# A change to a kernel

A Trainium2 kernel in raw Bass. Each change is traced through the code before it is run; then its result is given, and at the end why.

## The inputs

From the reference program:

~~~python
D_MODEL = 2048
BATCH = 1
SEQ = 256
DEPTH = 1
N_HEADS = 16
QK_NOPE_DIM = 128
QK_ROPE_DIM = 64
QK_HEAD_DIM = QK_NOPE_DIM + QK_ROPE_DIM
V_HEAD_DIM = 128
Q_LORA_RANK = 512
KV_LORA_RANK = 512
ROPE_THETA = 10000.0
Q_BLOCK = 128
POOL_WINDOWS = (2, 4, 8, 16)
POOL_GROUPS = 4
POOL_GROUP_DIM = D_MODEL // 8
POOL_WIDTH = POOL_GROUPS * POOL_GROUP_DIM
N_BRANCHES = 2
D_FF = (8 * D_MODEL + 3 * 256 - 1) // (3 * 256) * 256
EPS = 1e-6
IN_SPLITS = (Q_LORA_RANK, KV_LORA_RANK, QK_ROPE_DIM, POOL_WIDTH, N_BRANCHES * D_MODEL)
D_IN = sum(IN_SPLITS)
CHUNK = 64
SB_HEADS = 8
SB_HEAD_DIM = 128
SB_WIDTH = SB_HEADS * SB_HEAD_DIM
SGU_GROUPS = 8
SGU_GROUP_DIM = 128
SGU_WIDTH = SGU_GROUPS * SGU_GROUP_DIM
SGU_LEN = 128
D_FF_2 = 4 * D_MODEL
IN_COLS = 3 * SB_WIDTH + 2 * SGU_WIDTH + 2 * D_MODEL
_drawn_inputs = setup_inputs
def setup_inputs(seed=0):
    out = dict(first_inputs(seed))
    for name, value in second_inputs(seed + 1).items():
        if name != "x":
            out[name + "_2"] = value
    return out
def setup_inputs(seed=0):
    import zlib
    import numpy as np
    out = dict(_drawn_inputs(seed))
    spreads = {}
    factors = {'attn_norm_g': 4.413,
     'b_gate': 8.0,
     'q_a_norm_g': 8.0,
     'kv_a_norm_g': 8.0,
     'q_norm_g': 8.0,
     'k_norm_g': 8.0,
     'pool_scale': 14.532,
     'ffn_norm_g': 12.816,
     'g_q_2': 200.0,
     'g_k_2': 200.0,
     'sgu_ln_g_2': 38.384,
     'sgu_ln_b_2': 200.0,
     'b_spatial_2': 31.616,
     'g_mix_2': 5.24,
     'g_ff_2': 8.0}
    for name, (base, spread) in spreads.items():
        noise = np.random.default_rng([zlib.crc32(name.encode()), seed]).standard_normal(out[name].shape)
        drawn = base * np.exp(spread * noise) if base else spread * noise
        out[name] = __import__('jax').numpy.asarray(drawn.astype(out[name].dtype))
    for name, factor in factors.items():
        out[name] = (out[name] * factor).astype(out[name].dtype)
    return out
~~~

## The kernel

This version passes the check below. Parts that the changes do not touch are left out, as marked.

~~~python
import numpy as np
import concourse.bass as bass
from concourse import mybir
F32 = mybir.dt.float32
F32R = mybir.dt.float32r
I32 = mybir.dt.int32
ALU = mybir.AluOpType
ACT = mybir.ActivationFunctionType
AX = mybir.AxisListType
P = 128
TOK = 2
S = TOK * P
D = 2048
KC = D // P
N = 512
EPS = 1e-6
Q_RANK, KV_RANK, ROPE, POOL = 512, 512, 64, 1024
NOPE, VDIM, HEADS = 128, 128, 16
# ... lines 19 to 26 left out
PAIRS = HEADS // 2
SM_SCALE = QK ** -0.5
SB = 1024
SB_HEADS = 8
# ... lines 31 to 38 left out
RAW = 4
SPLIT = 4
LEAD = 4
LO_CREDIT = 2 * RAW
# ... lines 43 to 48 stand in the diff
TWO_PI = 2 * np.pi
PI_1 = 6.28125
# ... lines 51 to 77 left out
class At:
    def __init__(self, name, i=0):
        gran = panel = 0
# ... lines 81 to 91 left out
    def gran(self, p, k=0):
        return self.i * self.per + (self.gran0 + self.starts[p] + k)
    def slot(self, p, k=0):
        return (self.gran0 + self.starts[p] + k) % SPLIT
# ... lines 96 to 103 left out
    def pair(self, p):
        return (self.panel0 + p) % 2
def two_blocks(nc, x, positions, attn_norm_g, w_in, b_gate, q_a_norm_g, w_q_b, kv_a_norm_g, w_kv_b,
# ... lines 107 to 117 left out
    xres = place("xres", [P, TOK, D])
# ... lines 119 to 121 left out
    w_hi = place("w_hi", [P, SPLIT, 2, N], F32R)
    w_lo = place("w_lo", [P, SPLIT, 2, N], F32R)
    mix = place("mix", [P, TOK, 2 * D])
    act_t = place("act_t", [P, KC, S])
    low_at = at_byte[0]
    low_hi = place("low_hi", [P, 8, S], F32R)
    low_lo = place("low_lo", [P, 8, S], F32R)
    qk_t = place("qk_t", [P, 16, S], offset=low_at)
# ... lines 130 to 140 left out
    def part(start, *shape):
        size = int(np.prod(shape))
        ap = arena[:, start:start + size]
        if len(shape) == 2:
            return ap.rearrange("p (a b) -> p a b", a=shape[0])
        if len(shape) == 3:
            return ap.rearrange("p (a b c) -> p a b c", a=shape[0], b=shape[1])
        return ap
# ... lines 149 to 174 left out
    turn_out = part(5120, 4, 4 * TOK, 32)
# ... lines 176 to 178 left out
    turn_t = [turn_out, part(3072, 4, 4 * TOK, 32)]
# ... lines 180 to 182 left out
    vb = part(4096, TOK, SB)
    z_neg = part(0, 384)
# ... lines 185 to 191 stand in the diff
    qk_sq = mix[:, 1, D + 1024:2 * D].rearrange("p (a b) -> p a b", a=TOK)
    ln_g, ln_b = mix[:, 0, 0:SGU], mix[:, 0, SGU:2 * SGU]
    ws_raw = mix[:, 1, 0:1024].rearrange("p (g j) -> p g j", g=GROUPS)
    ws_t = mix[:, 1, 1024:2048].rearrange("p (g i) -> p g i", g=GROUPS)
# ... lines 196 to 198 left out
    cq_rows = mix[:, :, D:D + N]
    ckv_rows = mix[:, :, D + N:D + 2 * N]
    u_rows = mix[:, :, D + 2 * N:2 * D]
    ident = con[:, C_ID:C_ID + P]
    causal = con[:, C_CAUSAL:C_CAUSAL + 384]
    after = con[:, C_AFTER:C_AFTER + P]
# ... lines 205 to 214 left out
    ln_mv, ln_inv = small[:, 40:44], small[:, 44:46]
    ln_stats = small[:, 48:72]
    pairs = [nc.alloc_psum_tensor(f"pair{i}", [P, TOK, N], F32) for i in range(2)]
    aux = nc.alloc_psum_tensor("aux", [P, 4, N], F32)
    third = aux[:, 2:4, :]
    sem = nc.alloc_semaphore
    raw_loaded = [sem(f"raw_loaded{r}") for r in range(RAW)]
    hi_ready = sem("hi_ready")
    lo_ready = sem("lo_ready")
    gran_used = sem("gran_used")
# ... lines 225 to 244 left out
    lhs_ready = sem("lhs_ready")
# ... lines 246 to 252 left out
    low_ready = sem("low_ready")
# ... lines 254 to 271 left out
    av_stored = sem("av_stored")
# ... lines 273 to 278 left out
    moved = sem("moved")
    hid_hi_ready = sem("hid_hi_ready")
    moved_taken = sem("moved_taken")
# ... lines 282 to 293 left out
    log_a = sem("log_a")
# ... lines 295 to 300 stand in the diff
        return ap.rearrange("(t p) n -> p t n", p=P)
    block = nc.Block()
    with block:
        @block.sync
        def _(sp):
            def load(at, p, w, col, row0=0, groups=None):
                kch, n = at.panels[p]
                for g in range(kch // 4) if groups is None else groups:
                    k = 2 * g
                    sp.wait_ge(lo_ready, at.gran(p, k) + 2)
# ... lines 311 to 316 left out
            for b in range(4):
                blk = slice(b * N, (b + 1) * N)
                if b == 0:
                    sp.dma_start(xres[:, 0, blk], x[0, 0:P, blk]).then_inc(x_first, 16)
                    sp.dma_start(xres[:, 1, blk], x[0, P:S, blk]).then_inc(x_loaded[0], 16)
                else:
                    sp.dma_start(xres[:, :, blk], token_rows(x[0])[:, :, blk]).then_inc(x_loaded[b], 16)
                if b < 2:
                    rows = w1[b * 4 * P:(b + 1) * 4 * P, COL_POOL:COL_POOL + N].rearrange("(c p) n -> p c n", p=P)
                    sp.dma_start(raw[:, b, 0:2, :], rows[:, 0:2]).then_inc(raw_first[b], 16)
                    sp.dma_start(raw[:, b, 2:4, :], rows[:, 2:4]).then_inc(raw_loaded[b], 16)
# ... lines 328 to 385 left out
            with sp.Fori(0, NB2 - 2) as i:
                ffn2_block(At("ffn2", i), i)
            ffn2_block(At("ffn2_last"), NB2 - 2)
# ... lines 389 to 399 stand in the diff
                pool.dma_start(dst, row.partition_broadcast(P)).then_inc(loaded[what], 16)
# ... lines 401 to 416 left out
            nc.gpsimd.memset(mix[:, :, D:2 * D], 1.0).then_inc(mix_ones, 1)
# ... lines 418 to 421 left out
            def move(b, first=False, src=turn_in, dst=turn_out):
                pool.wait_ge(flipped, b + 1)
                if not first:
                    pool.wait_ge(moved_taken, b)
                pool.sem_inc(moving, 1)
                for f in range(4):
                    for a in range(4):
                        pool.dma_start(dst[f * 32:(f + 1) * 32, a], src[a * 32:(a + 1) * 32, f]
                                       ).then_inc(moved, 16)
            def move_rows(n):
                pool.wait_ge(row_flipped, n + 1)
                if n >= 2:
                    r, f, kq = BLOCKS[n - 2]
                    pool.wait_ge(lhs_ready, 8 * f + 2 * kq + 2)
# ... lines 436 to 465 left out
        def _(act):
            def hi(at, p, k0, k1, after_panel=None):
                for k in range(k0, k1):
                    width = at.panels[p][1] if after_panel is None else after_panel
                    act.wait_ge(raw_loaded[at.raw_slot(p, k)], at.loads(p, k))
                    act.wait_ge(gran_used, at.gran(p, k) + 1)
                    h = (at.gran0 + at.starts[p] + k) % 2
                    nc.scalar.activation(w_hi[:, at.slot(p, k), :, 0:width],
                                         raw[:, at.raw_slot(p, k), 2 * h:2 * h + 2, 0:width],
                                         ACT.Copy).then_inc(hi_ready, 1)
            def panel_done(at, p):
                act.wait_ge(gran_used, at.end(p) + SPLIT)
# ... lines 478 to 489 left out
            def x_norm(n_roots):
                root(n_roots, x_inv, x_inv)
            def piece(r, p, free=None):
                act.wait_ge(turned, {1: 3, 2: 5, 3: 13, 4: 15, 5: 17}[r] + p)
                if free is not None:
                    act.wait_ge(gran_used, free)
                kq, t = p // 2, p % 2
                nc.scalar.activation(lhs_hi[:, 4 * kq:4 * kq + 4, t * P:(t + 1) * P],
                                     aux[:, p % 4, :].rearrange("p (c t) -> p c t", c=4),
                                     ACT.Copy).then_inc(lhs_hi_ready, 1)
# ... lines 500 to 505 left out
            def first_half(b):
                act.wait_ge(raw_first[b], 16)
                act.wait_ge(gran_used, at.gran(0, 2 * b) + 1)
                nc.scalar.activation(w_hi[:, at.slot(0, 2 * b), :, :], raw[:, b, 0:2, :],
                                     ACT.Copy).then_inc(hi_ready, 1)
            def scaled_pieces(kq):
                for p in (2 * kq, 2 * kq + 1):
                    t = p % 2
                    act.wait_ge(scaled, p + 1)
                    nc.scalar.activation(lhs_hi[:, 4 * kq:4 * kq + 4, t * P:(t + 1) * P],
                                         mix[:, t, kq * N:(kq + 1) * N].rearrange("p (c t) -> p c t", c=4),
                                         ACT.Copy).then_inc(lhs_hi_ready, 1)
            def moved_block(n, kq, free):
                act.wait_ge(row_moved[n % 2], 256 * (n // 2) + 256)
                act.wait_ge(gran_used, free)
                nc.scalar.activation(hid_rows(lhs_hi, 4 * kq), turn_t[n % 2].rearrange("p a n i -> p n a i"),
                                     ACT.Copy).then_inc(lhs_hi_ready, 2)
            def refill(kq):
                nc.scalar.activation(lhs_hi[:, 4 * kq:4 * kq + 4, :], act_t[:, 4 * kq:4 * kq + 4, :],
                                     ACT.Copy).then_inc(lhs_hi_ready, 1)
# ... lines 526 to 537 left out
            act.sem_inc(gran_used, SPLIT)
# ... lines 539 to 604 left out
            def turned_low():
                for q in range(4):
                    act.wait_ge(low_turned, q + 1)
                    c0, t = 4 * (q // 2), q % 2
                    nc.scalar.activation(low_hi[:, c0:c0 + 4, t * P:(t + 1) * P],
                                         aux[:, q, :].rearrange("p (c t) -> p c t", c=4),
                                         ACT.Copy).then_inc(low_hi_ready, 1)
# ... lines 612 to 631 left out
            def attend_d(u):
                act.wait_ge(p_turned, u)
                nc.scalar.activation(p_t, aux[:, 2:4, 0:384], ACT.Copy).then_inc(p_copied, 1)
            def attend_e(u):
                act.wait_ge(av_done, u)
                nc.scalar.activation(act_t[:, bass.ds(u * 2 - 2, 2), :],
                                     aux[:, 0, :].rearrange("p (h t) -> p h t", h=2), ACT.Copy
                                     ).then_inc(av_stored, 1)
# ... lines 640 to 650 left out
            def sub(at, p, u, has_last, last=False):
                if has_last:
# ... lines 653 to 655 left out
                if has_last:
# ... lines 657 to 660 left out
                if has_last:
                    attend_c(u)
# ... lines 663 to 668 stand in the diff
                if has_last:
                    attend_e(u)
# ... lines 671 to 681 stand in the diff
                for s in range(2):
                    sub(At("heads", i), 3 * s, i * 2 + (1 + s), True)
            sub(At("heads_last"), 0, PAIRS - 1, True, True)
            at = At("attn_o")
            attend_a(PAIRS)
            hi(at, 0, 4, 8)
            attend_b(PAIRS)
            hi(at, 0, 8, 10)
            attend_c(PAIRS)
            hi(at, 0, 10, 12)
            attend_d(PAIRS)
# ... lines 693 to 707 left out
            def hid_turn(b, c0=0, first=0):
                act.wait_ge(moved, (b + first) * 256 + 256)
                nc.scalar.activation(hid_rows(low_hi, c0), turn_out.rearrange("p a n i -> p n a i"),
                                     ACT.Copy).then_inc(hid_hi_ready, 1)
# ... lines 712 to 720 left out
            x_norm(11)
            act.wait_ge(x_inv_ready, 2)
            gate_function(at, 0, 0, ACT.Sigmoid, pairs[at.pair(0)][:])
            hi(at, 1, 4, 8)
# ... lines 725 to 732 stand in the diff
                    hi(at, 2 + j, 0, 2)
                hi(at, 5, 2, 4)
                if last:
# ... lines 736 to 755 left out
            def values2(at, p):
                panel_done(at, p)
                for t in range(TOK):
                    nc.scalar.activation(vb[:, t, (p - 8) * N:(p - 7) * N], pairs[at.pair(p)][:, t, :],
                                         ACT.Copy, scale=x_inv[:, t:t + 1])
                act.drain().then_inc(gelu_done, 1)
            def next_key(head):
# ... lines 763 to 768 stand in the diff
            for p in range(1, 10):
                panel_done(at, p - 1)
                src = pairs[at.pair(p - 1)]
                if p <= 4:
                    act.wait_ge(qk2_sq, 2 * p - 1)
                    for t in range(TOK):
                        nc.scalar.activation(qk_sq[:, t, :], src[:, t, :], ACT.Square,
                                             scale=x_inv[:, t:t + 1])
# ... lines 777 to 786 stand in the diff
                        nc.scalar.activation(dst[:, t, (p - 1) % 2 * N:((p - 1) % 2 + 1) * N], src[:, t, :],
                                             ACT.Gelu, scale=x_inv[:, t:t + 1])
                    act.drain().then_inc(gelu_done, 1)
                    if p == 6:
                        act.wait_ge(moved, 256 * (T_WS + 1))
                        nc.scalar.activation(ws_t.rearrange("p g (a i) -> p g a i", a=4),
                                             turn_out.rearrange("p a n i -> p n a i"),
# ... lines 794 to 800 stand in the diff
                    def gated_half(b):
                        act.wait_ge(moved, 256 * (T_US + b + 1))
# ... lines 803 to 812 stand in the diff
                act.wait_ge(z_done, head + 1)
# ... lines 814 to 818 left out
                nc.scalar.activation(v_head, vb[:, :, bass.ds(head * P, P)], ACT.Copy)
                act.drain().then_inc(values_copied, 1)
                hi(at, p, 4, 6)
                if not last:
                    next_key(head + 1)
# ... lines 824 to 826 left out
                if last:
                    for kq in range(3):
                        act.wait_ge(gran_used, at.gran(p, 2 * kq + 2) + SPLIT)
# ... lines 830 to 839 left out
                act.wait_ge(av_done, head + PAIRS + 1)
                nc.scalar.activation(act_t[:, bass.ds(head + 8, 1), :].rearrange("p a t -> p (a t)"),
                                     aux[:, 2, 0:S], ACT.Copy)
                act.drain().then_inc(av_stored, 1)
# ... lines 844 to 858 left out
                hi(at, p, 8, 12)
# ... lines 860 to 867 stand in the diff
                hi(at, 0, 4, 8)
# ... lines 869 to 874 left out
                if last:
# ... lines 876 to 883 left out
        def _(dve):
            v = nc.vector
            def lo(at, p, k0, k1, width=None):
                for k in range(k0, k1):
                    n = at.panels[p][1] if width is None else width
                    h = (at.gran0 + at.starts[p] + k) % 2
                    dve.wait_ge(hi_ready, at.gran(p, k) + 1)
                    v.tensor_tensor(w_lo[:, at.slot(p, k), :, 0:n],
                                    raw[:, at.raw_slot(p, k), 2 * h:2 * h + 2, 0:n],
                                    w_hi[:, at.slot(p, k), :, 0:n].bitcast(F32),
                                    ALU.subtract).then_inc(lo_ready, 1)
            def panel_done(at, p):
                dve.wait_ge(gran_used, at.end(p) + SPLIT)
            def inverse_root(n_roots, dst, src, count, between=None):
                v.tensor_scalar(dst, src, 1.0 / count, EPS, ALU.mult, ALU.add).then_inc(ms_ready, 1)
# ... lines 899 to 903 left out
            def x_norm(n_sums, n_roots):
                dve.wait_ge(sumsq, n_sums + 1)
                v.tensor_reduce(ss[:, 0:2], x_ss, AX.X, ALU.add)
                dve.drain()
                inverse_root(n_roots, x_inv, ss[:, 0:2], D)
                dve.sem_inc(x_inv_ready, 1)
# ... lines 910 to 914 left out
            def pieces(n_hi, kq):
                for p in (2 * kq, 2 * kq + 1):
                    dst = slice(p % 2 * P, (p % 2 + 1) * P)
                    dve.wait_ge(lhs_hi_ready, n_hi + p + 1)
                    v.tensor_tensor(lhs_lo[:, 4 * kq:4 * kq + 4, dst],
                                    aux[:, p % 4, :].rearrange("p (c t) -> p c t", c=4),
                                    lhs_hi[:, 4 * kq:4 * kq + 4, dst].bitcast(F32),
                                    ALU.subtract).then_inc(lhs_ready, 1)
            def refill(n_hi, kq):
                dve.wait_ge(lhs_hi_ready, n_hi + kq + 1)
                c = slice(4 * kq, 4 * kq + 4)
                v.tensor_tensor(lhs_lo[:, c, :], act_t[:, c, :], lhs_hi[:, c, :].bitcast(F32),
                                ALU.subtract).then_inc(lhs_ready, 2)
# ... lines 928 to 934 left out
            def moved_block(n_hi, n, kq):
                dve.wait_ge(lhs_hi_ready, n_hi + 2 * kq + 2)
                v.tensor_tensor(hid_rows(lhs_lo, 4 * kq), turn_t[n % 2].rearrange("p a n i -> p n a i"),
                                hid_rows(lhs_hi, 4 * kq).bitcast(F32), ALU.subtract).then_inc(lhs_ready, 2)
# ... lines 939 to 998 left out
            dve.sem_inc(lo_ready, LO_CREDIT)
# ... lines 1000 to 1004 left out
            for b in range(4):
# ... lines 1006 to 1011 left out
                for p in (2 * b, 2 * b + 1):
                    t = p % 2
                    dve.wait_ge(lhs_hi_ready, p + 1)
                    v.tensor_tensor(lhs_lo[:, 4 * b:4 * b + 4, t * P:(t + 1) * P],
                                    mix[:, t, b * N:(b + 1) * N].rearrange("p (c t) -> p c t", c=4),
                                    lhs_hi[:, 4 * b:4 * b + 4, t * P:(t + 1) * P].bitcast(F32),
                                    ALU.subtract).then_inc(lhs_ready, 1)
# ... lines 1019 to 1027 left out
            def low_norm(p, n_sums, n_roots, gains, rows):
# ... lines 1029 to 1032 left out
                for t in range(TOK):
                    ins = v.scalar_tensor_tensor(rows[:, t, :], pairs[at.pair(p)][:, t, :],
                                                 cq_inv[:, t:t + 1], gains, ALU.mult, ALU.mult)
                dve.drain().then_inc(evac_done, 1)
            for p in range(1, 5):
                if p > 1:
                    lo(at, p, 0, 4)
                panel_done(at, p - 1)
                if p <= 2:
# ... lines 1042 to 1047 stand in the diff
                if p == 4:
                    dve.wait_ge(loaded["qk"], 32)
                    dve.wait_ge(kr_sq, 1)
                    for t in range(TOK):
                        v.scalar_tensor_tensor(krr[:, t, :], pairs[at.pair(2)][:, 1, t * ROPE:(t + 1) * ROPE],
                                               x_inv[:, t:t + 1], gain_k[:, NOPE:QK], ALU.mult, ALU.mult)
                    dve.drain().then_inc(evac_done, 1)
                    rope(krr[:], krr[:], part(256, TOK, ROPE), part(384, TOK, ROPE), None)
# ... lines 1056 to 1062 stand in the diff
            lo(nxt, 0, 0, 4)
            for j in range(8):
                dve.wait_ge(low_hi_ready, j // 2 * 2 + 2)
                v.scalar_tensor_tensor(low_lo[:, j, :], aux[:, j // 2, (j % 2) * S:(j % 2 + 1) * S],
                                       cols[:, j:j + 1], low_hi[:, j, :].bitcast(F32),
                                       ALU.mult, ALU.subtract).then_inc(low_ready, 1)
            panel_done(at, 4)
# ... lines 1070 to 1078 left out
            def turned_low():
                for q in range(4):
                    dve.wait_ge(low_hi_ready, 8 + q + 1)
                    c0, t = 4 * (q // 2), q % 2
                    v.tensor_tensor(low_lo[:, c0:c0 + 4, t * P:(t + 1) * P],
                                    aux[:, q, :].rearrange("p (c t) -> p c t", c=4),
                                    low_hi[:, c0:c0 + 4, t * P:(t + 1) * P].bitcast(F32),
                                    ALU.subtract).then_inc(low_ready, 1)
# ... lines 1087 to 1121 left out
            def sub(at, p, u, has_last, last=False):
# ... lines 1123 to 1129 left out
                if has_last:
                    attend_c(u)
                lo(at, p + 2, 0, 2)
                panel_done(at, p)
                dve.wait_ge(loaded["bias"], u * 16 + 16)
                for t in range(TOK):
                    v.scalar_tensor_tensor(gate_tmp[:, t, :], pairs[at.pair(p)][:, t, :], x_inv[:, t:t + 1],
                                           bias, ALU.mult, ALU.add)
# ... lines 1138 to 1143 stand in the diff
                qp = pairs[at.pair(p + 1)][:, :, 0:2 * QK].rearrange("p t (h d) -> p t h d", h=2)
                v.tensor_tensor(q_rows, qp, gain_q.unsqueeze(1).unsqueeze(1).broadcast_to([P, TOK, 2, QK]),
                                ALU.mult)
# ... lines 1147 to 1154 stand in the diff
                dve.wait_ge(kv_sq, u + 1)
                v.tensor_reduce(ss[:, 4:8].rearrange("p (t h) -> p t h", t=TOK), squares[:, :, :, 0:NOPE],
                                AX.X, ALU.add)
                kp = pairs[at.pair(p + 2)][:].rearrange("p t (h d) -> p t h d", h=2)[:, :, :, 0:NOPE]
                v.tensor_tensor(k_rows[:, :, :, 0:NOPE], kp,
                                gain_k[:, 0:NOPE].unsqueeze(1).unsqueeze(1).broadcast_to([P, TOK, 2, NOPE]),
                                ALU.mult)
# ... lines 1162 to 1168 stand in the diff
            with dve.Fori(0, (PAIRS - 2) // 2) as i:
                for s in range(2):
                    sub(At("heads", i), 3 * s, i * 2 + (1 + s), True)
            sub(At("heads_last"), 0, PAIRS - 1, True, True)
            def add_branch(pair, col):
                a = mix[:, :, bass.ds(col + D, N)]
                m = mix[:, :, bass.ds(col, N)]
                v.tensor_tensor(a, a, pairs[pair][:], ALU.mult)
                dve.drain().then_inc(evac_done, 1)
                v.tensor_tensor(m, m, a, ALU.add)
                dve.drain().then_inc(rows_ready, 2)
            def add_x(at, p, col, pair=None):
                panel_done(at, p)
                xs = xres[:, :, col:col + N]
                ps = pairs[at.pair(p) if pair is None else pair][:]
# ... lines 1184 to 1192 left out
            dve.wait_ge(av_stored, PAIRS)
# ... lines 1194 to 1229 left out
            def hid_turn(b, c0=0):
                dve.wait_ge(hid_hi_ready, b + 1)
                v.tensor_tensor(hid_rows(low_lo, c0), turn_out.rearrange("p a n i -> p n a i"),
                                hid_rows(low_hi, c0).bitcast(F32), ALU.subtract).then_inc(moved_taken, 1)
            def flip(b, src, dst=turn_in):
                if b is not None:
                    dve.wait_ge(moved, b * 256)
# ... lines 1237 to 1257 left out
            x_norm(3, 11)
            silu_gate(at, 0, 0)
            lo(at, 1, 4, 8)
            lo(at, 1, 8, 12)
# ... lines 1262 to 1269 stand in the diff
                lo(at, 3, 0, 2)
                times_up(at, 1, i + 1)
                for j in range(4):
                    lo(at, 2 + j, 4, 6)
                    if last and j == 2:
# ... lines 1275 to 1368 left out
            def head2(at, p, head, last=False):
# ... lines 1370 to 1395 left out
                dve.wait_ge(gate_out, head + PAIRS + 1)
# ... lines 1397 to 1403 left out
            dve.wait_ge(av_stored, 2 * PAIRS)
# ... lines 1405 to 1426 left out
            def last_mix():
                panel_done(at, 1)
                add_branch(at.pair(1), 3 * N)
# ... lines 1430 to 1432 left out
            def relu_square(at, b, src):
# ... lines 1434 to 1436 left out
                                           ALU.mult, ALU.mult)
# ... lines 1438 to 1445 stand in the diff
                lo(at, 1, 0, 2)
# ... lines 1447 to 1449 left out
                for j in range(4):
                    lo(at, 1 + j, 4, 6)
                    if last and j == 2:
                        hid_turn(NB1 + NB2 - 1, 4)
                    add_x(at, 1 + j, j * N, j % 2)
            with dve.Fori(0, NB2 - 2) as i:
# ... lines 1456 to 1485 stand in the diff
                ps = pairs[at.pair(p)] if ps is None else ps
                kch = at.panels[p][0]
                groups = range(kch // 4) if groups is None else groups
# ... lines 1489 to 1495 stand in the diff
            def pieces(r, f, kq):
                pe.wait_ge(rows_ready, 8 * r + 2 * kq + 2)
                for p in (2 * kq, 2 * kq + 1):
                    if p >= 4:
                        pe.wait_ge(lhs_ready, 8 * f + p - 3)
                    for c in range(4):
                        ins = turn(aux[:, p % 4, c * P:(c + 1) * P],
                                   mix[:, p % 2, (4 * kq + c) * P:(4 * kq + c + 1) * P])
                    ins.then_inc(turned, 1)
            def gemm_after(at, f, left, c0=0, r=None, ps=None):
                for g in range(4):
                    pe.wait_ge(lhs_ready, 8 * f + 2 * g + 2)
# ... lines 1508 to 1533 left out
            def first_granule(k):
                s = at.slot(0, k)
                ps = pairs[at.pair(0)]
                parts = [(c, t, 2 * k + c, slice(t * P, (t + 1) * P)) for t in range(TOK) for c in range(2)]
                pe.wait_ge(hi_ready, at.gran(0, k) + 1)
# ... lines 1539 to 1542 left out
                for c, t, ch, tok in parts:
                    if c == 0:
                        pe.wait_ge(lhs_ready, k // 2 * 2 + t + 1)
                    nc.tensor.matmul(ps[:, t, :], lhs_lo[:, ch, tok], w_hi[:, s, c, :], start=False, stop=False)
                pe.wait_ge(lo_ready, at.gran(0, k) + 1 + LO_CREDIT)
                for c, t, ch, tok in parts:
                    mm = nc.tensor.matmul(ps[:, t, :], lhs_hi[:, ch, tok], w_lo[:, s, c, :], start=False,
                                          stop=ch == KC - 1)
                mm.then_inc(gran_used, 1)
# ... lines 1552 to 1561 left out
            for k in range(KC // 2):
                pe.wait_ge(lo_ready, at.gran(2, k) + 1 + LO_CREDIT)
                s = at.slot(2, k)
                for c in range(2):
                    ch = 2 * k + c
                    nc.tensor.matmul(dst, w_hi[:, s, c, 0:P], lhs_hi[:, ch, :], start=ch == 0, stop=False)
                    nc.tensor.matmul(dst, w_lo[:, s, c, 0:P], lhs_hi[:, ch, :], start=False, stop=False)
                    mm = nc.tensor.matmul(dst, w_hi[:, s, c, 0:P], lhs_lo[:, ch, :], start=False,
                                          stop=ch == KC - 1)
                mm.then_inc(gran_used, 1)
# ... lines 1572 to 1580 left out
            for c in range(8):
                dst = aux[:, c // 2, (c % 2) * S:(c % 2 + 1) * S]
                ch = slice(c * P, (c + 1) * P)
                nc.tensor.matmul(dst, u_rows[:, 0, ch], pool_a[:, c // 2, 0:S], start=True, stop=False)
                mm = nc.tensor.matmul(dst[:, P:S], u_rows[:, 1, ch], pool_a[:, c // 2, S:S + P],
                                      start=False, stop=True)
                if c % 2:
                    mm.then_inc(pool_mm, 1)
            gemm(at, 4, wide)
            pe.wait_ge(pool_out, 1)
            for j in range(8):
                dst = aux[:, j // 2, (j % 2) * S:(j % 2 + 1) * S]
                g, d = j // 2, j % 2
                for c in range(2):
                    mm = nc.tensor.matmul(dst, w_grp[:, g, c, d * P:(d + 1) * P], act_t[:, 2 * g + c, :],
                                          start=c == 0, stop=c == 1)
                if j % 2:
                    mm.then_inc(pool_mm, 1)
            with pe.Fori(0, 2) as i:
                for p in range(2):
                    for g in range(2):
                        pe.wait_ge(low_ready, 4 * g + 4)
# ... lines 1603 to 1621 left out
            def score(u):
                pe.wait_ge(qk_copied, u)
                parts = [(h, t, slice(t * P, (2 * t + 1) * P)) for h in range(2) for t in range(TOK)]
# ... lines 1625 to 1627 left out
                for h, t, c in parts:
                    mm = nc.tensor.matmul(aux[:, h, c], q_rope[:, t * P:(t + 1) * P],
                                          k_rope[:, h, 0:(t + 1) * P], start=False, stop=t == 1)
                mm.then_inc(scored, 1)
# ... lines 1632 to 1637 left out
            def values(u):
                pe.wait_ge(p_copied, u)
                for h in range(2):
                    dst = aux[:, 0, h * S:(h + 1) * S]
                    nc.tensor.matmul(dst, v_rows[:, 0, h, :], p_t[:, h, 0:S], start=True, stop=False)
                    mm = nc.tensor.matmul(dst[:, P:S], v_rows[:, 1, h, :], p_t[:, h, S:S + P],
                                          start=False, stop=True)
                mm.then_inc(av_done, 1)
            def sub(at, p, u, has_last):
                gemm(at, p, wide, groups=[0, 1])
                if has_last:
                    turn_qk(u)
                else:
                    turn_low()
                gemm(at, p, wide, groups=[2])
# ... lines 1653 to 1663 stand in the diff
            sub(At("heads_first"), 0, 0, False)
            with pe.Fori(0, (PAIRS - 2) // 2) as i:
                for s in range(2):
                    sub(At("heads", i), 3 * s, i * 2 + (1 + s), True)
            sub(At("heads_last"), 0, PAIRS - 1, True)
            at = At("attn_o")
            pe.wait_ge(lhs_ready, 10)
# ... lines 1671 to 1685 stand in the diff
            gemm(at, 4, wide)
            gemm(at, 5, wide)
            at = At("out")
            gemm_after(at, 2, wide, 0, 1)
            for p in range(1, 4):
                gemm(at, p, wide)
            at = At("ffn_first")
            gemm_after(at, 3, wide, 0, 2)
            gemm(at, 1, wide)
            def block(at, i, last=False):
                gemm(at, 0, wide)
                gemm(at, 1, wide)
                pe.wait_ge(moved_taken, i + 1)
# ... lines 1699 to 1704 left out
            pe.wait_ge(moved_taken, NB1)
# ... lines 1706 to 1711 left out
            def spatial():
                pe.wait_ge(ln_done, 1)
                for g in range(GROUPS):
                    mm = nc.tensor.matmul(aux[:, g // 2, (g % 2) * S:(g % 2 + 1) * S].rearrange("p (t d) -> p t d", t=TOK),
                                          ws_t[:, g, :], vs[:, :, g * P:(g + 1) * P], start=True, stop=True)
                    if g % 2:
                        mm.then_inc(sgu_mm, 1)
# ... lines 1719 to 1747 left out
            for g in range(2):
                pe.wait_ge(lhs_ready, 8 * 5 + 2 * g + 2)
                gemm(at, 0, wide, 0, [g])
            for g in range(2):
                pe.wait_ge(lhs_ready, 8 * 5 + 2 * g + 6)
# ... lines 1753 to 1761 left out
            for p in range(1, 4):
                gemm(at, p, wide)
            at = At("ffn2_first")
            gemm_after(at, 7, wide, 0, 5)
            def block2(at, i, last=False):
                gemm(at, 0, wide, ps=third)
                pe.wait_ge(moved_taken, i + (NB1 + T_FF2 + 1))
                for j in range(4):
                    gemm(at, 1 + j, low, ps=pairs[j % 2])
            with pe.Fori(0, NB2 - 2) as i:
                block2(At("ffn2", i), i)
# ... lines 1773 to 1780 stand in the diff
        "sgu_ln_g_2", "sgu_ln_b_2", "w_spatial_2", "b_spatial_2", "w_oa_2", "w_ob_2", "w_out_2",
        "g_ff_2", "w_ff1_2", "w_ff2_2"]
# ... lines 1783 to 1797 left out
        lo = np.maximum(dst + 1 - w, 0)
# ... lines 1799 to 1816 left out
~~~

## The check

Each version is built for the chip and then run in the instruction-level simulator with its race detector on. The run must end, and the outputs must be finite and agree with the reference within bounds. A version can fail by a data race, a semaphore race, a deadlock, NaN or inf, wrong values, a read of memory that it has not written, or a refusal by the build. The simulator fills memory that was never written with NaN and refuses most reads of bytes that still belong to an earlier tile.

## Change 1, to the kernel above

~~~diff
--- before.py
+++ after.py
@@ -43,6 +43,7 @@
 EVAC_CREDIT = 2
 NB1 = D_FF // N
 NB2 = D_FF2 // N
+TAIL = [(0, 3 * N, 4 * N), (1, 3 * N, 3 * N + 256), (1, 3 * N + 256, 4 * N)]
 T_QK, T_WS, T_US, T_FF2 = NB1, NB1 + 4, NB1 + 5, 7
 C_ID, C_CAUSAL, C_AFTER, C_ONES, C_PAST, C_FREQ = 0, 128, 512, 640, 768, 896
 C_END = 928
@@ -185,7 +186,7 @@
     z_pos = part(384, 384)
     z_abs = part(768, 384)
     att = part(1152, 384)
-    k_head = part(1536, S)
+    k_head = mix[:, 1, (SB_HEADS - 1) * N:(SB_HEADS - 1) * N + S]
     v_head = part(1792, TOK, P)
     gain_qk = mix[:, 0, D:2 * D]
     qk_rows = mix[:, 1, D:D + 1024].rearrange("p (a b) -> p a b", a=TOK)
@@ -295,6 +296,8 @@
     a_exp = sem("a_exp")
     a_ready = sem("a_ready")
     out_done = sem("out_done")
+    tail_mm = sem("tail_mm")
+    tail_rows = sem("tail_rows")
     def hid_rows(low, c0):
         return low[:, c0:c0 + 4, :].rearrange("p c (t a i) -> p (c t) a i", t=TOK, a=4)
     def token_rows(ap):
@@ -389,11 +392,14 @@
             for j in range(4):
                 load(At("ffn2_last"), 5 + j, w_ff2_2[0], j * N, (NB2 - 1) * N)
             last = At("ffn2_last")
-            for j in range(4):
+            for j in range(3):
                 sp.wait_ge(evac_done, last.panel(5 + j) + 1 + EVAC_CREDIT)
                 sp.dma_start(token_rows(out[0])[:, :, j * N:(j + 1) * N],
                              xres[:, :, j * N:(j + 1) * N]).then_inc(out_done, 16)
-            sp.wait_ge(out_done, 4 * 16)
+            for n, (t, c0, c1) in enumerate(TAIL):
+                sp.wait_ge(tail_rows, n + 1)
+                sp.dma_start(out[0, t * P:(t + 1) * P, c0:c1], xres[:, t, c0:c1]).then_inc(out_done, 16)
+            sp.wait_ge(out_done, (3 + len(TAIL)) * 16)
         @block.gpsimd
         def _(pool):
             def to_all(dst, row, what):
@@ -663,6 +669,9 @@
                 hi(at, p + 2, 0, 2)
                 if has_last:
                     attend_d(u)
+                if last:
+                    panel_done(at, p)
+                    refill(0)
                 act.wait_ge(gate_in, u + 1)
                 nc.scalar.activation(gate_tmp, gate_tmp, ACT.Sigmoid).then_inc(gate_out, 1)
                 rows_q(at, p + 1, u)
@@ -671,11 +680,10 @@
                 hi(at, p + 2, 2, 4, N)
                 if last:
                     act.drain()
-                    refill(0)
+                    refill(1)
                 rows_kv(at, p + 2, u)
                 hi(at, p + 2, 4, 6, N)
                 if last:
-                    refill(1)
                     refill(2)
             sub(At("heads_first"), 0, 0, False)
             with act.Fori(0, (PAIRS - 2) // 2) as i:
@@ -725,8 +733,9 @@
             hi(at, 1, 8, 12)
             def block(at, i, last=False):
                 hi(at, 0, 4, 8)
+                hi(at, 1, 0, 2)
                 hid_turn(i)
-                hi(at, 1, 0, 4)
+                hi(at, 1, 2, 4)
                 gate_function(at, 0, i + 1, ACT.Sigmoid, pairs[at.pair(0)][:])
                 hi(at, 1, 4, 8)
                 for j in range(4):
@@ -763,6 +772,10 @@
                 nc.scalar.activation(k_head, qk_t[:, bass.ds(head + 8, 1), :].rearrange("p a t -> p (a t)"),
                                      ACT.Copy)
                 act.drain().then_inc(keys_copied, 1)
+            def qk_moved(b):
+                act.wait_ge(moved, 256 * (T_QK + b + 1))
+                nc.scalar.activation(hid_rows(qk_t, 4 * b), turn_out.rearrange("p a n i -> p n a i"),
+                                     ACT.Copy).then_inc(moved_taken, 1)
             x_norm(12)
             hi(at, 0, 8, 12)
             act.wait_ge(x_inv_ready, 3)
@@ -777,10 +790,10 @@
                     act.drain().then_inc(qk2_sq, 1)
                     hi(at, p, 4, 5)
                     root(12 + p, inv, inv)
-                    hi(at, p, 5, 12)
-                    act.wait_ge(moved, 256 * (T_QK + p))
-                    nc.scalar.activation(hid_rows(qk_t, 4 * p - 4), turn_out.rearrange("p a n i -> p n a i"),
-                                         ACT.Copy).then_inc(moved_taken, 1)
+                    hi(at, p, 5, 7)
+                    if p > 1:
+                        qk_moved(p - 2)
+                    hi(at, p, 7, 12)
                 elif p <= 8:
                     dst = vs if p <= 6 else us
                     for t in range(TOK):
@@ -794,7 +807,10 @@
                                              ACT.Copy).then_inc(moved_taken, 1)
                         act.drain().then_inc(ws_ready, 1)
                         root(17, ln_inv, ln_inv)
-                    hi(at, p, 4, 12)
+                    hi(at, p, 4, 7)
+                    if p == 5:
+                        qk_moved(3)
+                    hi(at, p, 7, 12)
                 else:
                     values2(at, 8)
                     hi(at, 9, 4, 6)
@@ -803,10 +819,10 @@
                         nc.scalar.activation(hid_rows(act_t, 4 * b), us_t.rearrange("p a n i -> p n a i"),
                                              ACT.Copy).then_inc(moved_taken, 1)
                     gated_half(0)
-                    hi(at, 9, 6, 10)
+                    hi(at, 9, 6, 8)
+                    next_key(0)
+                    hi(at, 9, 8, 10)
                     gated_half(1)
-                    act.drain()
-                    next_key(0)
                     hi(at, 9, 10, 12)
             values2(at, 9)
             def head2(at, p, head, last=False):
@@ -860,8 +876,8 @@
             bridge(5, at, 3, nxt, lambda: squares_of(2, at, 2))
             squares_of(3, at, 3)
             at = At("ffn2_first")
+            x_norm(18)
             hi(at, 0, 8, 12)
-            x_norm(18)
             act.wait_ge(x_inv_ready, 4)
             gate_function(at, 0, NB1, ACT.Relu, pairs[at.pair(0)][:])
             def block2(at, i, last=False):
@@ -1042,6 +1058,8 @@
                     for t in range(TOK):
                         v.tensor_scalar(u_rows[:, t, (p - 1) * N:p * N], pairs[at.pair(p - 1)][:, t, :],
                                         x_inv[:, t:t + 1], None, ALU.mult)
+                        if p == 2:
+                            lo(at, 2, 4 + 2 * t, 6 + 2 * t)
                     dve.drain().then_inc(evac_done, 1)
                 if p == 2:
                     rope_tables()
@@ -1056,7 +1074,8 @@
                 if p == 4:
                     dve.wait_ge(loaded["cq"], 32)
                     low_norm(3, 1, 1, gain_cq, cq_rows)
-                lo(at, p, 4, 8)
+                if p != 2:
+                    lo(at, p, 4, 8)
                 if p == 1:
                     rope_angles()
             nxt = At("pool")
@@ -1138,6 +1157,9 @@
                 dve.drain().then_inc(evac_done, 1)
                 dve.sem_inc(gate_in, 1)
                 dve.sem_inc(bias_used, 1)
+                if last:
+                    dve.wait_ge(av_stored, PAIRS - 2)
+                    refill(8, 0)
                 dve.wait_ge(q_sq, u * 2 + 1)
                 v.tensor_reduce(ss[:, 0:4].rearrange("p (t h) -> p t h", t=TOK), squares, AX.X, ALU.add)
                 dve.drain().then_inc(q_sq, 1)
@@ -1147,8 +1169,7 @@
                 dve.drain().then_inc(evac_done, 1)
                 lo(at, p + 2, 2, 4, N)
                 if last:
-                    dve.wait_ge(av_stored, PAIRS - 2)
-                    refill(8, 0)
+                    refill(8, 1)
                 dve.wait_ge(gate_out, u + 1)
                 m = mix[:, :, bass.ds(u * N, N)]
                 v.tensor_tensor(m, m, gate_tmp, ALU.mult)
@@ -1162,7 +1183,6 @@
                 dve.drain().then_inc(evac_done, 1)
                 lo(at, p + 2, 4, 6, N)
                 if last:
-                    refill(8, 1)
                     refill(8, 2)
             sub(At("heads_first"), 0, 0, False)
             dve.wait_ge(mix_ones, 1)
@@ -1262,8 +1282,9 @@
             times_up(at, 1, None)
             def block(at, i, last=False):
                 lo(at, 0, 4, 8)
+                lo(at, 1, 0, 2)
                 hid_turn(i)
-                lo(at, 1, 0, 4)
+                lo(at, 1, 2, 4)
                 silu_gate(at, 0, i + 1)
                 lo(at, 1, 4, 8)
                 lo(at, 2, 0, 2)
@@ -1438,8 +1459,8 @@
                 dve.drain().then_inc(evac_done, 1)
                 dve.sem_inc(hid_ready, 1)
                 flip(b + T_FF2, by_chunk(hid))
+            x_norm(5, 18)
             lo(at, 0, 8, 12)
-            x_norm(5, 18)
             relu_square(at, NB1, pairs[at.pair(0)][:])
             def block2(at, i, last=False):
                 lo(at, 0, 4, 8)
@@ -1456,30 +1477,32 @@
                 block2(At("ffn2", i), i)
             at = At("ffn2_last")
             block2(at, NB2 - 2, True)
-            for j in range(4):
+            for j in range(3):
                 if j < 2:
                     lo(at, 5 + j, 4, 6)
                 add_x(at, 5 + j, j * N, j % 2)
+            for n, (t, c0, c1) in enumerate(TAIL):
+                dve.wait_ge(tail_mm, n + 1)
+                v.tensor_tensor(xres[:, t, c0:c1], xres[:, t, c0:c1], pairs[1][:, t, c0 - 3 * N:c1 - 3 * N], ALU.add)
+                dve.drain().then_inc(tail_rows, 1)
         @block.tensor
         def _(pe):
-            def group(at, p, g, left, c0, ps, start, stop):
+            def granule(at, p, k, left, c0, ps, start=True, stop=True):
                 kch, n = at.panels[p]
                 hi_t, lo_t = left
-                for h in range(2):
-                    k = 2 * g + h
-                    pe.wait_ge(lo_ready, at.gran(p, k) + 1 + LO_CREDIT)
-                    s = at.slot(p, k)
-                    for c in range(2):
-                        ch = 2 * k + c
-                        for t in range(TOK):
-                            tok = slice(t * P, (t + 1) * P)
-                            x_hi, x_lo = hi_t[:, c0 + ch, tok], lo_t[:, c0 + ch, tok]
-                            nc.tensor.matmul(ps[:, t, 0:n], x_hi, w_hi[:, s, c, 0:n],
-                                             start=start and ch == 0, stop=False)
-                            nc.tensor.matmul(ps[:, t, 0:n], x_hi, w_lo[:, s, c, 0:n], start=False, stop=False)
-                            mm = nc.tensor.matmul(ps[:, t, 0:n], x_lo, w_hi[:, s, c, 0:n], start=False,
-                                                  stop=stop and ch == kch - 1)
-                    mm.then_inc(gran_used, 1)
+                s = at.slot(p, k)
+                parts = [(c, t, c0 + 2 * k + c, slice(t * P, (t + 1) * P)) for c in range(2) for t in range(TOK)]
+                pe.wait_ge(hi_ready, at.gran(p, k) + 1)
+                for c, t, ch, tok in parts:
+                    nc.tensor.matmul(ps[:, t, 0:n], hi_t[:, ch, tok], w_hi[:, s, c, 0:n],
+                                     start=start and k == 0 and c == 0, stop=False)
+                for c, t, ch, tok in parts:
+                    nc.tensor.matmul(ps[:, t, 0:n], lo_t[:, ch, tok], w_hi[:, s, c, 0:n], start=False, stop=False)
+                pe.wait_ge(lo_ready, at.gran(p, k) + 1 + LO_CREDIT)
+                for c, t, ch, tok in parts:
+                    mm = nc.tensor.matmul(ps[:, t, 0:n], hi_t[:, ch, tok], w_lo[:, s, c, 0:n], start=False,
+                                          stop=stop and 2 * k + c == kch - 1)
+                mm.then_inc(gran_used, 1)
             def bank_free(at, p):
                 pe.wait_ge(evac_done, at.panel(p) - 1 + EVAC_CREDIT)
             def gemm(at, p, left, c0=0, groups=None, ps=None, start=True, stop=True):
@@ -1489,7 +1512,8 @@
                 if groups[0] == 0:
                     bank_free(at, p)
                 for g in groups:
-                    group(at, p, g, left, c0, ps, start, stop)
+                    granule(at, p, 2 * g, left, c0, ps, start, stop)
+                    granule(at, p, 2 * g + 1, left, c0, ps, start, stop)
             wide, low = (lhs_hi, lhs_lo), (low_hi, low_lo)
             def turn(dst, src):
                 return nc.tensor.transpose(dst, src, ident[0:src.shape[0], :])
@@ -1653,11 +1677,13 @@
                 if has_last:
                     score(u)
                 gemm(at, p, wide, groups=[3])
+                if not has_last:
+                    pe.wait_ge(low_ready, 12)
+                bank_free(at, p + 1)
+                granule(at, p + 1, 0, low, 0, pairs[at.pair(p + 1)])
                 if has_last:
                     turn_p(u)
-                else:
-                    pe.wait_ge(low_ready, 12)
-                gemm(at, p + 1, low)
+                granule(at, p + 1, 1, low, 0, pairs[at.pair(p + 1)])
                 if has_last:
                     values(u)
                 gemm(at, p + 2, low, 4)
@@ -1671,15 +1697,20 @@
             gemm(at, 0, wide, groups=[0], stop=False)
             pe.wait_ge(lhs_ready, 12)
             gemm(at, 0, wide, groups=[1], stop=False)
+            pe.wait_ge(lhs_ready, 14)
+            granule(at, 0, 4, wide, 0, pairs[at.pair(0)], stop=False)
             turn_qk(PAIRS)
-            pe.wait_ge(lhs_ready, 14)
-            gemm(at, 0, wide, groups=[2], stop=False)
+            granule(at, 0, 5, wide, 0, pairs[at.pair(0)], stop=False)
+            bank_free(at, 1)
+            granule(at, 1, 0, wide, 0, pairs[at.pair(1)], stop=False)
             score(PAIRS)
-            gemm(at, 1, wide, groups=[0], stop=False)
+            granule(at, 1, 1, wide, 0, pairs[at.pair(1)], stop=False)
+            granule(at, 1, 2, wide, 0, pairs[at.pair(1)], stop=False)
             turn_p(PAIRS)
-            gemm(at, 1, wide, groups=[1], stop=False)
+            granule(at, 1, 3, wide, 0, pairs[at.pair(1)], stop=False)
             values(PAIRS)
-            gemm(at, 1, wide, groups=[2], stop=False)
+            granule(at, 1, 4, wide, 0, pairs[at.pair(1)], stop=False)
+            granule(at, 1, 5, wide, 0, pairs[at.pair(1)], stop=False)
             pe.wait_ge(lhs_ready, 16)
             for p in range(2):
                 gemm(at, 2 + p, wide, KC - 4, start=False)
@@ -1773,8 +1804,20 @@
             at = At("ffn2_last")
             block2(at, NB2 - 2, True)
             pe.wait_ge(moved_taken, NB1 + NB2 + T_FF2)
-            for j in range(4):
+            for j in range(3):
                 gemm(at, 5 + j, low, 4, ps=pairs[j % 2])
+            bank_free(at, 8)
+            pe.wait_ge(lo_ready, at.gran(8, 1) + 1 + LO_CREDIT)
+            for t, c0, c1 in TAIL:
+                tok, cs = slice(t * P, (t + 1) * P), slice(c0 - 3 * N, c1 - 3 * N)
+                for ch in range(4):
+                    s, c = at.slot(8, ch // 2), ch % 2
+                    ps = pairs[1][:, t, cs]
+                    first = ch == 0
+                    nc.tensor.matmul(ps, low_hi[:, 4 + ch, tok], w_hi[:, s, c, cs], start=first, stop=False)
+                    nc.tensor.matmul(ps, low_hi[:, 4 + ch, tok], w_lo[:, s, c, cs], start=False, stop=False)
+                    mm = nc.tensor.matmul(ps, low_lo[:, 4 + ch, tok], w_hi[:, s, c, cs], start=False, stop=ch == 3)
+                mm.then_inc(tail_mm, 1)
 _INS = ["x", "positions", "attn_norm_g", "w_in", "b_gate", "q_a_norm_g", "w_q_b", "kv_a_norm_g",
         "w_kv_b", "q_norm_g", "k_norm_g", "w_attn_o", "w_pool_grp", "pool_scale", "w_pool_o", "w_out",
         "ffn_norm_g", "w_ffn_gate", "w_ffn_up", "w_ffn_down", "g_mix_2", "w_in_2", "g_q_2", "g_k_2",
~~~

### Trace

1. The diff, hunk by hunk.
 - TAIL: three pieces, (t=0, cols 1536:2048), (t=1, 1536:1792), (t=1, 1792:2048).
 - `k_head` moves from arena 1536 to `mix[:, 1, 3584:3840]`.
 - New semaphores `tail_mm` and `tail_rows`; the SP output becomes 3 DMAs plus 3 tail DMAs.
 - ACT and DVE: `refill(0)` and `refill(1)` move earlier in the last `sub`, writing `lhs_hi`/`lhs_lo`.
 - `hid_turn(i)` moves between granules 0-1 and 2-3 of panel 1, on both engines.
 - `qk_moved(b)` is deferred by one panel; `next_key(0)` moves before `gated_half(1)`.
 - `x_norm(18)` goes before `hi`/`lo(0, 8, 12)`.
 - DVE: `lo(2, 4..8)` is woven into the evacuation at p == 2.
 - DVE ends with three tail adds from `pairs[1]`.
 - PE: `group` becomes `granule`, with a `hi_ready` wait before the `lo_ready` wait; granules are placed around the turns in `sub` and attn_o; the last panel becomes tail matmuls.

2. `granule`. Is `w_hi` ready, and is the accumulation right? `pe.wait_ge(hi_ready, at.gran(p, k) + 1)` covers hi·hi and lo·hi. `lo_ready >= gran + 1 + LO_CREDIT` precedes the `w_lo` products. `start` is set only on k=0, c=0, once per t, and each t is a separate 2 KiB bank. The last matmul of the granule raises `gran_used`. For kch=4, k=1, c=1: 2k+c = 3 = kch-1, so stop falls right. This closes.

3. `sub` on PE. Panel p+1 has two granules. `bank_free(at, p + 1)` now precedes granule 0. It needs panel p-1 evacuated, which DVE does in the previous `sub`, or in the pool loop before the first one. `low_ready` 12 is waited for before granule 0 in the first `sub`. Can granule 0 before `turn_p` starve? `hi` and `lo` of p+1 come before those of p+2, and the printed `lo(at, p + 2, 0, 2)` follows `attend_c(u)`; the exact place of `lo(p + 1, ...)` is in left-out lines. The printed lines show no cycle.

4. Refills in the last `sub`. `refill(0)` on ACT overwrites `lhs_hi` chunks 0..3 after `panel_done(at, p)`. Panel p is the last reader of `wide`; p+1 and p+2 use `low`. DVE waits for `av_stored` 6, and chunks 0..11 come from `attend_e(1..6)`. Counts: `lhs_hi_ready` 9, 10, 11; `lhs_ready` 10, 12, 14. These are the values attn_o waits for. ACT reaches `refill(1)` before `rows_kv`, and DVE `refill(8, 1)` needs only that. This closes.

5. attn_o. PE waits for `lhs_ready` 14 and runs granule 4 before `turn_qk(PAIRS)`. ACT order is `attend_a`, `hi(0, 4, 8)`, `attend_b`. If `attend_a` needed the turned q/k, this would deadlock. Its body is left out. The five ACT stages against PE's four (turn, score, turn, values) leave room for `attend_a` to come before the turn, but that is not settled by printed lines. Granules 6 and 7 lie within `hi(0, 4, 8)`, 8 and 9 within `hi(0, 8, 10)`, and 10 and 11 come before `attend_d`. No failure is shown.

6. `k_head`. Its bytes are `qk_sq[:, 1, 0:256]`. The last use of `qk_sq` is at p = 4, where `qk2_sq` passes between the engines; `next_key(0)` runs at p = 9. `next_key` reads `qk_t`, whose last block is written at p = 5, with ACT drains at p = 5..8 between. `(SB_HEADS - 1) * N` appears to be head 7's gate span; ACT's `z_done` wait appears to put that write after the scores. The rest of those lines is left out. No fault is shown.

7. `qk_moved`. b = 0, 1, 2 at p = 2, 3, 4 and b = 3 at p = 5, before `T_WS` at p = 6, so the `moved_taken` order holds. `flip(b)` waits for `moved >= b*256`, that is, move b-1. For p = 4 that is move T_QK+2, which needs block 1 taken, done by ACT at p = 3. This closes. `vb` at 4096..6144 covers `turn_out` at 5120, but `values2` comes after p = 6.

8. FFN blocks and `x_norm`. `hi(1, 0, 2)` needs granules (0, 4) and (0, 5) consumed. PE runs panels 0 and 1 before it waits for `moved_taken`, so no cycle. `x_norm` moves on both engines together. The `lo(2, 4..8)` weave needs ACT's `hi(2, 4..)` not to wait for DVE's `rope_tables`; those ACT lines are left out.

9. Tail, semaphores. `bank_free(at, 8)` gives the evacuation of panel 6, the former user of `pairs[1]`. The wait on `lo_ready` at granule (8, 1) covers both granules, whose `lo` is still issued at j = 1 as `lo(at, 6, 4, 6)`. `tail_mm` runs 1, 2, 3; `tail_rows` runs 1, 2, 3 through `dve.drain()`. `out_done` totals 6 × 16. Shapes agree: 512, 256, 256.

10. Tail, banks. `pairs` is `[P, TOK, N]` F32, so `pairs[1][:, 1, :]` is 512 × 4 = 2048 bytes, one whole bank. Piece n=0 fills the t=0 bank; n=1 fills columns 0:256 of the t=1 bank and n=2 columns 256:512 of that same bank. Can DVE read while PE writes there? PE's loop has no wait between pieces: after `mm.then_inc(tail_mm, 1)` for n=1 it issues the 12 matmuls of n=2 at once. DVE waits for `tail_mm` 2 and then reads `pairs[1][:, 1, 0:256]`. Nothing makes PE's n=2 matmuls wait for that read, or the read wait for `tail_mm` 3.

11. Does disjointness of columns excuse it? The Trainium skill's PSUM page states that a TensorE write against a VectorE access in one bank × quadrant collides even at disjoint columns, and that accesses must be guarded by bank, not address. All 128 partitions take part. In time, twelve 256-column matmuls follow immediately while the DVE add starts on the n=1 increment, so the overlap is nearly certain. The n=0 read is safe, since PE is then in the other bank. The n=2 `start=True` clears the bits of the whole bank, but n=1 is already complete, so values do not suffer from that.

12. Weighing. The left-out orders in steps 5 and 8 leave possible deadlocks that nothing printed supports. The tail's shared bank is an unordered PE write against a DVE read on every schedule. The forecast is a reported PSUM bank conflict in the last output columns.

Verdict before the run: it fails with a data race (chance of passing: 17 in 100).

### Result

The version failed with a data race.

~~~text
PsumBankConflict: PSUM bank conflict (core 0): DVE READ(pair1) and the earlier PE WRITE(pair1) both use PSUM bank 3, partitions 0-31, and nothing orders them: the earlier instruction is PE instruction #11750 and engine DVE is only synchronized with PE instructions through #11738.
Prior Instruction I-13002 :  PE Matmult out=[dt.float32@pair1_set+768:[[1024, 128], [1, 256]]] in=[dt.float32r@w_hi_53_set+3840:[[4096, 128], [1, 256]], dt.float32r@low_lo_58_set+1920:[[2048, 128], [1, 128]]] start_tensor_calc=False stop_tensor_calc=True tile_size=(128, 128) tile_position=(0, 0)  update:S[tail_mm]++1
Current Instruction I-5788 : DVE TensorTensor wait:S[tail_mm]>=2 out=[dt.float32@xres_49_set+3584:[[4096, 128], [1, 256]]] in=[dt.float32@xres_49_set+3584:[[4096, 128], [1, 256]], dt.float32@pair1_set+512:[[1024, 128], [1, 256]]] op=AluOpType.add 
~~~

## Trying a fix

Steps 10 and 11 found this. The prior matmul, `pair1_set+768`, #11750, ends piece 2; the add at `+512` waits only for `tail_mm` 2, hence #11738, twelve earlier. Piece 2 needs another free bank; `pairs[0]`, evacuated after panel 7, keeps the overlap that a wait for `tail_rows` would lose.

~~~diff
--- before.py
+++ after.py
@@ -45,4 +45,5 @@
 NB2 = D_FF2 // N
 TAIL = [(0, 3 * N, 4 * N), (1, 3 * N, 3 * N + 256), (1, 3 * N + 256, 4 * N)]
+TAIL_PAIR = (1, 1, 0)
 T_QK, T_WS, T_US, T_FF2 = NB1, NB1 + 4, NB1 + 5, 7
 C_ID, C_CAUSAL, C_AFTER, C_ONES, C_PAST, C_FREQ = 0, 128, 512, 640, 768, 896
@@ -1484,5 +1485,6 @@
             for n, (t, c0, c1) in enumerate(TAIL):
                 dve.wait_ge(tail_mm, n + 1)
-                v.tensor_tensor(xres[:, t, c0:c1], xres[:, t, c0:c1], pairs[1][:, t, c0 - 3 * N:c1 - 3 * N], ALU.add)
+                v.tensor_tensor(xres[:, t, c0:c1], xres[:, t, c0:c1],
+                                pairs[TAIL_PAIR[n]][:, t, c0 - 3 * N:c1 - 3 * N], ALU.add)
                 dve.drain().then_inc(tail_rows, 1)
         @block.tensor
@@ -1809,9 +1811,11 @@
             bank_free(at, 8)
             pe.wait_ge(lo_ready, at.gran(8, 1) + 1 + LO_CREDIT)
-            for t, c0, c1 in TAIL:
+            for n, (t, c0, c1) in enumerate(TAIL):
+                if TAIL_PAIR[n] == 0:
+                    pe.wait_ge(evac_done, at.panel(8) + EVAC_CREDIT)
                 tok, cs = slice(t * P, (t + 1) * P), slice(c0 - 3 * N, c1 - 3 * N)
                 for ch in range(4):
                     s, c = at.slot(8, ch // 2), ch % 2
-                    ps = pairs[1][:, t, cs]
+                    ps = pairs[TAIL_PAIR[n]][:, t, cs]
                     first = ch == 0
                     nc.tensor.matmul(ps, low_hi[:, 4 + ch, tok], w_hi[:, s, c, cs], start=first, stop=False)
~~~

The three pieces now lie in three banks, so no add shares a bank with a later piece. The new wait equals the count SP uses for panel 7's evacuation, `panel(7) + 1 + EVAC_CREDIT`; DVE raises it before its first tail wait, so no cycle arises. The risks are the left-out body of `add_x`, on which that count rests, and a fault hidden behind the conflict, such as in the final values. Chance of passing: 88 in 100.

The patched version passed the check.

The pass confirms that the three tail pieces and their adds are ordered bank by bank; the patched version was not run on a chip. The patch cures the fault and keeps the split tail, with the n=1 add still free to overlap the n=2 matmuls. In return, those matmuls now wait for panel 7's evacuation. The forecast leaned on the left-out body of `add_x`; the passing run bears its count out.

## Why change 1 failed

The deciding rule comes from the Trainium skill's PSUM page: a TensorE write and a VectorE access are kept apart by bank and quadrant, even at disjoint columns. A chip would be harmed if the two overlap: the same page measures a `PSUM_COLLISION` error and mostly wrong data for colliding readers. Before the change, the whole-panel `add_x` waited in `panel_done` for the panel to finish.

The trace in hindsight. Step 10 decided it, and step 11 supplied the bank rule. One detail in step 6 is false: at p = 5 the ACT drain comes before `qk_moved(3)` writes the last block of `qk_t`, so of the drains it names only those at p = 6..8 stand between that write and `next_key(0)`; `values2(at, 8)` adds another at p = 9, and its finding stands. Steps 3, 5, 6 and 8 leaned on left-out lines (the place of `lo(p + 1, ...)`, the body of `attend_a`, the last gate write, ACT's granules beside `rope_tables`). Step 11's "nearly certain" overlap in time is a guess that no run shows; the missing order is what the checker reports. The patched version keeps the code of those four doubts, so the possible deadlocks and the `k_head` overlap did not fail this check.

To carry over. When a change splits a PSUM result so that one piece is read while the next is being computed, work out each piece's bank in bytes: two column ranges of one bank in the same 32-partition quadrant need an order between the TensorE write and the VectorE or ScalarE read, or separate banks.
